# A change to a kernel

A Trainium2 kernel in Tile for eight cores. Each change is traced through the code before it is run; then its result is given, and at the end why.

## The inputs

From the reference program:

~~~python
D_MODEL = 1024
BATCH = 1
SEQ = 256
DEPTH = 2
GRID_W = 64
CTX_LEN = 256
EPS = 1e-6
NEG_INF = -1e30
W_A = 256
W_B = 256
W_C = 256
W_D = 256
D_MIX = W_A + W_B + W_C + W_D
N_GROUPS = 4
GROUP_W = D_MIX // N_GROUPS
CONV_A = 3
CONV_B = 31
CHUNK = 128
H_C = 4
DH_C = W_C // H_C
H_D = 4
DH_D = W_D // H_D
WIN_R = 8
WIN_C = 16
OFF_A = 0
OFF_B = OFF_A + 3 * W_A
OFF_C = OFF_B + 2 * W_B
OFF_D = OFF_C + 2 * W_C
OFF_KV = OFF_D + W_D
IN_COLS = OFF_D + 3 * W_D
D_FF = 2816
N_EXPERTS = 8
TOP_K = 2
D_FF_EXPERT = 3584
MOE_BLOCK = 128
N_DENSE = (DEPTH + 1) // 2
N_MOE = DEPTH // 2
kernel_name = "hybrid_headgroup_dit_moe"
_drawn_inputs = setup_float32
def setup_float32(seed: int = 0) -> dict:
    key = jax.random.key(0)
    ks = jax.random.split(key, 32)
    L = DEPTH
    def nrm(k, shape, scale):
        return jax.random.normal(k, shape, jnp.float32) * scale
    return {
        "x": nrm(ks[0], (BATCH, SEQ, D_MODEL), 1.0),
        "c": nrm(ks[1], (BATCH, D_MODEL), 1.0),
        "ctx": nrm(ks[2], (BATCH, CTX_LEN, D_MODEL), 1.0),
        "c_ctx": nrm(ks[3], (D_MODEL,), 1.0),
        "w_mod": nrm(ks[4], (L, D_MODEL, 6 * D_MODEL), 0.5 * D_MODEL ** -0.5),
        "b_mod": nrm(ks[5], (L, 6 * D_MODEL), 0.01),
        "norm1_g": 1.0 + nrm(ks[6], (L, D_MODEL), 0.1),
        "norm2_g": 1.0 + nrm(ks[7], (L, D_MODEL), 0.1),
        "w_in": nrm(ks[8], (L, D_MODEL, IN_COLS), D_MODEL ** -0.5),
        "conv_a_w": nrm(ks[9], (L, CONV_A, W_A), CONV_A ** -0.5),
        "conv_b_w": nrm(ks[10], (L, CONV_B, W_B), CONV_B ** -0.5),
        "conv_b_b": nrm(ks[11], (L, W_B), 0.02),
        "conv_ln_g": 1.0 + nrm(ks[12], (L, W_B), 0.1),
        "conv_ln_b": nrm(ks[13], (L, W_B), 0.1),
        "sgu_ln_g": 1.0 + nrm(ks[14], (L, W_C), 0.1),
        "sgu_ln_b": nrm(ks[15], (L, W_C), 0.1),
        "sgu_w": nrm(ks[16], (L, H_C, CHUNK, CHUNK), CHUNK ** -0.5),
        "sgu_b": 1.0 + nrm(ks[17], (L, H_C, CHUNK), 0.1),
        "rpb": nrm(ks[18], (L, H_D, 2 * WIN_R - 1, 2 * WIN_C - 1), 0.1),
        "group_g": 1.0 + nrm(ks[19], (L, D_MIX), 0.1),
        "w_out": nrm(ks[20], (L, D_MIX, D_MODEL), D_MIX ** -0.5),
        "ffn_w1": nrm(ks[21], (N_DENSE, D_MODEL, D_FF), D_MODEL ** -0.5),
        "ffn_w3": nrm(ks[22], (N_DENSE, D_MODEL, D_FF), D_MODEL ** -0.5),
        "ffn_w2": nrm(ks[23], (N_DENSE, D_FF, D_MODEL), D_FF ** -0.5),
        "router_w": nrm(ks[24], (N_MOE, D_MODEL, N_EXPERTS), D_MODEL ** -0.5),
        "router_b": nrm(ks[25], (N_MOE, N_EXPERTS), 0.01),
        "moe_w1": nrm(ks[26], (N_MOE, N_EXPERTS, D_MODEL, D_FF_EXPERT), D_MODEL ** -0.5),
        "moe_w3": nrm(ks[27], (N_MOE, N_EXPERTS, D_MODEL, D_FF_EXPERT), D_MODEL ** -0.5),
        "moe_w2": nrm(ks[28], (N_MOE, N_EXPERTS, D_FF_EXPERT, D_MODEL), D_FF_EXPERT ** -0.5),
        "final_g": 1.0 + nrm(ks[29], (D_MODEL,), 0.1),
    }
def setup_float32(seed=0):
    import zlib
    import numpy as np
    out = dict(_drawn_inputs(seed))
    spreads = {}
    factors = {'conv_b_b': 5.878,
     'sgu_ln_g': 3.414,
     'sgu_ln_b': 3.205,
     'sgu_b': 3.734,
     'rpb': 8.0,
     'router_b': 6.232}
    for name, (base, spread) in spreads.items():
        noise = np.random.default_rng([zlib.crc32(name.encode()), seed]).standard_normal(out[name].shape)
        drawn = base * np.exp(spread * noise) if base else spread * noise
        out[name] = __import__('jax').numpy.asarray(drawn.astype(out[name].dtype))
    for name, factor in factors.items():
        out[name] = (out[name] * factor).astype(out[name].dtype)
    return out
def setup_inputs():
    return {k: jnp.asarray(v).astype(jnp.bfloat16) for k, v in setup_float32(0).items()}
~~~

## The kernel

This version passes the check below. Parts that the changes do not touch are left out, as marked.

~~~python
from contextlib import ExitStack
import ml_dtypes
import numpy as np
import concourse.bass as bass
from concourse import mybir
from concourse.dve_ops import TENSOR_MUL_SAT
BF = mybir.dt.bfloat16
F32 = mybir.dt.float32
I32 = mybir.dt.int32
AF = mybir.ActivationFunctionType
OP = mybir.AluOpType
AX = mybir.AxisListType
ALL8 = ("core_a", "core_b", "hbm")
QUART = ("core_b", "hbm")
GROUP = [list(range(8))]
EPS = 1e-6
NEG = -1e30
FMAX = 3.4028234663852886e38
def input_shard_spec():
    return {
        "c": (None, ALL8),
        "c_ctx": (ALL8,),
# ... lines 23 to 36 left out
def _consts():
# ... lines 38 to 46 left out
    cen = np.tile(np.eye(64), (2, 1)) - 1.0 / 256
# ... lines 48 to 52 left out
def _core_table():
    t = np.zeros((8, 128, 4), np.float32)
    for r in range(8):
        t[r, :, 0] = 0.0 if r >= 4 else NEG
    return t
def kernel(tc, ins, outs):
    nc = tc.nc
    ins = {k: v[:] for k, v in ins.items()}
    V, S, T, G = nc.vector, nc.scalar, nc.tensor, nc.gpsimd
# ... lines 62 to 64 left out
    fdram = nc.inline_tensor(kf_np, name="kconstf")
# ... lines 66 to 74 left out
    ET = mybir.EngineType
    es.enter_context(tc.manual_schedule(engines={ET.SP, ET.Activation, ET.Pool}))
    LOGEXP, GELU, SILU = "natural_log_exp_and_others", "gelu_apprx_tanh_and_others", "silu_and_others"
    AR = es.enter_context(tc.sbuf_pool(name="arena", bufs=1))
    P = es.enter_context(tc.sbuf_pool(name="pers", bufs=1))
    KB = 1024
    EX = 22 * KB
    def eo(e):
        return (e % 6) * EX
    def ar(shape, dt, name, off):
        return AR.tile(shape, dt, name=name, offset=int(off))
    mixes = ExitStack()
    SCB = [mixes.enter_context(tc.sbuf_pool(name="mixs", bufs=1))]
    PS = es.enter_context(tc.psum_pool(name="ps", bufs=8))
    def psf():
        return PS.tile([128, 512], F32, name="ps", tag="ps")
    def psb():
        return PS.tile([128, 1024], BF, name="psb", tag="ps")
    cnt = [0]
    def sc(shape, dt=F32, tag=None):
        cnt[0] += 1
        return SCB[0].tile(shape, dt, name="s%d" % cnt[0], tag=tag or ("s%d" % cnt[0]))
    def sh(shape, dt, tag, nb):
        cnt[0] += 1
        a = SCB[0].tile([128, nb // 4], F32, name="s%d" % cnt[0], tag=tag)[:]
        n = int(np.prod(shape[1:]))
        if dt != F32:
            a = a.bitcast(dt)
        a = a[0:shape[0], 0:n]
        if len(shape) > 2:
            nm = ["a%d" % i for i in range(len(shape) - 1)]
            a = a.rearrange("p (%s) -> p %s" % (" ".join(nm), " ".join(nm)), **dict(zip(nm, shape[1:])))
        return a
    LP = SCB[0]
    block = [None, None, 0]
    def close_block():
        if block[0] is not None:
            block[0].__exit__(None, None, None)
            block[0] = None
    def open_block(*dsts):
        close_block()
        block[0] = tc.collective(replica_groups=GROUP, shared_outs=list(dsts), sems=len(dsts))
        block[1], block[2] = block[0].__enter__(), 0
    def exch(dst, src, **kw):
        cc = block[1]
        r = cc.sems[block[2]]
        block[2] += 1
        inc = cc.remote_dma_broadcast_einops(dst, src, remote_sem=r, **kw)
        cc.wait_inc(r, inc, acquire=[dst])
    def gather(dst, src):
        exch(dst, src, repeat="R p f -> S p R f")
    def scatter(dst, src):
        exch(dst, src, rearrange="R p (S f) -> S p R f", sizes={"S": 8})
    def warm(src, n):
        p = psf()
        for i in range(n):
            T.matmul(p[:, 0:src.shape[1]], lhsT=onesK[0:src.shape[0], :], rhs=src, start=True, stop=True)
    NWB = [512]
    epst = P.tile([128, 1], F32, name="epst")
    V.memset(epst[:], EPS)
    def rsq(dst, src, scale, p0, p1):
        n = int(np.prod(src.shape[1:]))
        t = sh([128, n], F32, "nw_v", NWB[0])[p0:p1]
        S.activation(out=t, in_=src, func=AF.Ln, scale=scale, bias=epst[p0:p1, 0:1])
        S.activation(out=dst, in_=t, func=AF.Exp, scale=-0.5)
    def gate(dst, prod):
        V.tensor_copy(dst, prod)
    def bc(ap, axis, n):
        a = ap.unsqueeze(axis)
        sh = list(a.shape)
        sh[axis] = n
        return a.to_broadcast(sh)
    LP = SCB[0]
    HF = LP.tile([128, 4096], BF, name="HF")
    HFh = [HF[:, q * 2048:q * 2048 + 2048].rearrange("p (r x) -> p r x", r=8) for q in range(2)]
    mg0 = LP.tile([128, 8, 34], F32, name="mg0")
    mg1 = LP.tile([128, 8, 20], F32, name="mg1")
    Y0 = LP.tile([128, 8, 64], BF, name="Y0")
    open_block(mg0[:], Y0[:], mg1[:], HFh[0], HFh[1])
    onesK = P.tile([128, 128], BF, name="onesK")
    V.memset(onesK[:], 1.0 / 1024.0)
    cT = P.tile([128, 2], BF, name="cT")
    kbt = P.tile([128, 960], BF, name="kbt")
# ... lines 158 to 162 left out
    X = ar([128, 4, 1024], BF, "X", 24 * KB)
# ... lines 164 to 175 left out
    H = ar([128, 8, 2, 8, 32], BF, "H", eo(5) + 14 * KB)
    WO0 = ar([128, 8, 1024], BF, "WO0", eo(3))
    WO1 = LP.tile([128, 8, 1024], BF, name="WO1")
    FO = ar([128, 8, 8, 64], BF, "FO", eo(4))
    Dp = LP.tile([128, 2, 16, 64], BF, name="Dp")
    def load_win(l, dst):
        vj = ins["w_in"][l].rearrange("(k p) (b j c) -> p k b j c", p=128, b=10, j=4)
        v = ins["w_in"][l].rearrange("(k p) n -> p k n", p=128)
        yield dst[:, :, 640:896], v[:, :, 1536:1792]
        for b in (9, 4, 5, 7, 8, 2, 3, 0, 1):
            yield dst[:, :, b * 64:b * 64 + 64], vj[:, :, b, bass.ds(j_sp, 1), :].rearrange("p k j c -> p k (j c)")
    def issue(stream, n, prod=None):
        for i in range(n):
            o, i_ = next(stream)
            if i == 0 and prod is not None:
                gate(o[0:1, 0, 0:1] if len(o.shape) == 3 else o[0:1, 0:1], prod)
            nc.sync.dma_start(out=o, in_=i_)
    V1 = ar([128, 128], BF, "V1", 32 * KB + 256)
    V2 = ar([128, 128], BF, "V2", 32 * KB + 512)
    sgub = P.tile([128, 2, 128], BF, name="sgub")
    sgug = P.tile([128, 4, 64], BF, name="sgug")
# ... lines 197 to 199 left out
    tbl = P.tile([128, 4], F32, name="tbl")
    fgr = P.tile([128, 128], BF, name="fgr")
# ... lines 202 to 209 left out
    S.activation(out=th[:], in_=cT[:], func=AF.Exp, scale=-1.0)
    V.tensor_scalar(out=th[:], in0=th[:], scalar1=1.0, scalar2=None, op0=OP.add)
    V.reciprocal(out=th[:], in_=th[:])
    slb = P.tile([128, 2], BF, name="slb")
    V.tensor_tensor(out=slb[:], in0=th[:], in1=cT[:], op=OP.mult)
# ... lines 215 to 217 left out
    identf = P.tile([128, 128], F32, name="identf")
    mp0 = P.tile([128, 34], F32, name="mp0")
    V.tensor_tensor(out=mp0[:, 32:34], in0=th[:], in1=cT[:], op=OP.mult)
# ... lines 221 to 224 left out
    slF = P.tile([128, 8, 2], BF, name="slF")
    def small_loads():
        nc.gpsimd.dma_start(out=sgub[0:1, :, :], in_=ins["sgu_b"].rearrange("l h p -> h l p"))
        nc.gpsimd.dma_start(out=sgug[:, 0:2, :], in_=ins["sgu_ln_g"].unsqueeze(0).to_broadcast([128, 2, 64]))
        nc.gpsimd.dma_start(out=sgug[:, 2:4, :], in_=ins["sgu_ln_b"].unsqueeze(0).to_broadcast([128, 2, 64]))
        for i, nm in enumerate(("conv_ln_g", "conv_ln_b", "conv_b_b")):
            nc.gpsimd.dma_start(out=V1[16 + 8 * i:24 + 8 * i, 64:128], in_=ins[nm].rearrange("l (j c) -> (l j) c", j=4))
        ggv = ins["group_g"].rearrange("l (g j c) -> g l j c", g=4, j=4)
        for h, u, g in ((0, 0, 0), (0, 1, 1), (1, 0, 3), (1, 1, 2)):
            nc.gpsimd.dma_start(out=V1[h * 8:h * 8 + 8, u * 64:u * 64 + 64], in_=ggv[g])
# ... lines 235 to 240 left out
    def load_wm_rest():
        v0 = ins["w_mod"][0].rearrange("(k p) n -> p k n", p=128)
        v1 = ins["w_mod"][1].rearrange("(k p) n -> p k n", p=128)
        for i in range(2):
            nc.sync.dma_start(out=wm2[:, i * 4:i * 4 + 4, 0:512], in_=v0[:, i * 4:i * 4 + 4, bass.ds(pid_sp * 512 + 2048, 512)])
        for i in range(4):
            nc.sync.dma_start(out=wm2[:, i * 2:i * 2 + 2, 512:1280], in_=v1[:, i * 2:i * 2 + 2, bass.ds(pid_sp * 768, 768)])
        nc.sync.dma_start(out=xo[0:32, :], in_=ins["ctx"][0, bass.ds(pid_sp * 32, 32), :])
        nc.sync.dma_start(out=xo[32:64, :], in_=ins["x"][0, bass.ds(pid_sp * 32, 32), :])
    def load_wout(l, dst):
        v = ins["w_out"][l].rearrange("(g j c) n -> c g j n", g=4, j=4)
        dv = dst[:].rearrange("p (h j) n -> p h j n", h=2)
        for h, u, g in ((0, 0, 0), (0, 1, 1), (1, 0, 3), (1, 1, 2)):
            yield dv[u * 64:u * 64 + 64, h], v[:, g]
# ... lines 255 to 257 left out
    def load_ffn():
        nc.sync.dma_start(out=F1[:], in_=ins["ffn_w1"][0].rearrange("(k p) n -> p k n", p=128))
        nc.sync.dma_start(out=F3[:], in_=ins["ffn_w3"][0].rearrange("(k p) n -> p k n", p=128))
        nc.sync.dma_start(out=F2[:, 0:2, :], in_=ins["ffn_w2"][0, 0:256, :].rearrange("(k p) n -> p k n", p=128))
        nc.sync.dma_start(out=F2[0:96, 2, :], in_=ins["ffn_w2"][0, 256:352, :])
    rw = P.tile([128, 8, 8], BF, name="rw")
    rb = P.tile([32, 8], BF, name="rb")
    def late_loads():
        nc.sync.dma_start(out=rw[:], in_=ins["router_w"][0].rearrange("(k p) n -> p k n", p=128))
        nc.sync.dma_start(out=rb[:], in_=ins["router_b"].to_broadcast([32, 8]))
        nc.sync.dma_start(out=fgr[:], in_=ins["final_g"][bass.ds(pid_sp * 128, 128)].unsqueeze(0).to_broadcast([128, 128]))
    wex = [None] * 8
    w2r = [None] * 6
    def pad(e):
        if w2r[e] is None:
            w2r[e] = ar([128, 1024], BF, "w2r_%d" % e, eo(e) + 20 * KB)
            G.memset(w2r[e][64:128, :], 0.0)
    def load_moe(e):
        w13 = ar([128, 8, 896], BF, "w13_%d" % e, eo(e))
        w2 = ar([128, 3, 1024], BF, "w2_%d" % e, eo(e) + 14 * KB)
        if e < 6:
            pad(e)
        wex[e] = (w13, w2, w2r[e % 6])
        v2 = ins["moe_w2"][0, e]
        todo = [(w2[:, 0:2], v2[0:256].rearrange("(k p) n -> p k n", p=128)), (w2[:, 2], v2[256:384]), (w2r[e % 6][0:64, :], v2[384:448])]
        v1 = ins["moe_w1"][0, e].rearrange("(k p) n -> p k n", p=128)
        v3 = ins["moe_w3"][0, e].rearrange("(k p) n -> p k n", p=128)
        todo = [(w13[:, i * 4:i * 4 + 4, 0:448], v1[:, i * 4:i * 4 + 4]) for i in range(2)] + \
            [(w13[:, i * 4:i * 4 + 4, 512:896], v3[:, i * 4:i * 4 + 4, 0:384]) for i in range(2)] + \
            [(w13[:, :, 448:512], v3[:, :, 384:448])] + todo
        for o, i_ in todo:
            yield o, i_
    stream = (x for e in range(8) for x in load_moe(e))
    def pull(n, prod=None):
        issue(stream, n, prod)
    ident = kbt[:, 0:128]
    jrev = kbt[:, 128:256]
# ... lines 295 to 299 left out
    one1 = P.tile([128, 64], BF, name="one1")
    V.memset(one1[:], 1.0)
    modv = P.tile([128, 96, 2], F32, name="modv")
    def tvec(rows, n, name):
        pt = psb()
        T.transpose(pt[:, 0:128], rows[:], ident[:])
        o = P.tile([128, n], F32, name=name)
        V.tensor_copy(o[:], pt[:, 0:n])
        return o
    sel2 = LP.tile([128, 64], BF, name="sel2")
    V.tensor_tensor(out=sel2[:], in0=ident[:, 0:64], in1=ident[:, 64:128], op=OP.add)
    swT = P.tile([128, 2, 128], BF, name="swT")
    bm = P.tile([128, 2, 2, 256], BF, name="bm")
    VT1 = P.tile([128, 40], F32, name="VT1")
    VT2 = P.tile([128, 38], F32, name="VT2")
    VT2b = P.tile([128, 32], BF, name="VT2b")
    cbb = P.tile([128, 2], F32, name="cbb")
# ... lines 317 to 319 left out
    for i in range(4):
# ... lines 321 to 325 left out
        elif i % 2 == 0:
            S.activation(out=junk[:], in_=X[:, i], func=AF.Square, accum_out=ss[:, i:i + 1])
        else:
            V.scalar_tensor_tensor(out=junk2[:], in0=X[:, i], scalar=1.0, in1=X[:, i], op0=OP.mult, op1=OP.mult,
                                   accum_out=ss[:, i:i + 1])
# ... lines 331 to 334 left out
        V.tensor_scalar(out=drs[:, i], in0=ident, scalar1=rs[:, i:i + 1], scalar2=None, op0=OP.mult)
    VT0 = tvec(V0, 128, "VT0")
    V.tensor_reduce(out=modv[:, 0:16, :].rearrange("p m s -> p (m s)"), in_=mg0[:, :, 0:32].rearrange("p r x -> p x r"), axis=AX.X, op=OP.add)
    V.tensor_tensor(out=modv[:, 0:16, :], in0=modv[:, 0:16, :], in1=bc(VT0[:, 0:16], 2, 2), op=OP.add)
    modb = P.tile([128, 96, 2], BF, name="modb")
    gs = P.tile([128, 4, 8, 2], F32, name="gs")
    def make_gs(i, chunk, grow):
        V.scalar_tensor_tensor(out=gs[:, i], in0=modv[:, chunk * 8:chunk * 8 + 8, :], scalar=1.0,
                               in1=bc(VT0[:, grow:grow + 8], 2, 2), op0=OP.add, op1=OP.mult)
    make_gs(0, 1, 96)
    gate(wm2[0:1, 0, 0:1], mg0[0:1, 0, 0:1])
    load_wm_rest()
    wout0 = load_wout(0, WO0)
    issue(wout0, 2)
    p2_ = psb()
    T.transpose(p2_[:, 0:128], V2[:], ident[:])
    S.activation(out=VT2b[:], in_=p2_[:, 0:32], func=AF.Copy, scale=0.5)
    S.copy(out=VT2[:], in_=p2_[:, 0:38])
    for l in range(2):
        G.tensor_tensor(out=Dp[:, l], in0=bc(sel2[:], 1, 16), in1=bc(VT2b[:, l * 16:l * 16 + 16], 2, 64), op=OP.mult)
    for d in range(8):
# ... lines 356 to 358 left out
        for s in range(2):
            o = H[:, d, s, :, :]
            i_ = pt[:, s * 256:s * 256 + 256].rearrange("p (r t) -> p r t", r=8)
            if s == 0 or d % 4 == 3:
                V.tensor_scalar(out=o, in0=i_, scalar1=gs[:, 0, d, s:s + 1], scalar2=modv[:, d, s:s + 1], op0=OP.mult, op1=OP.add)
            else:
                S.activation(out=o, in_=i_, func=AF.Identity, scale=gs[:, 0, d, s:s + 1], bias=modv[:, d, s:s + 1])
    def prep_cols():
        p1 = psb()
        T.transpose(p1[:, 0:128], V1[:], ident[:])
        V.tensor_copy(VT1[:], p1[:, 0:40])
        for l in range(2):
            V.tensor_copy(cbb[64:128, l:l + 1], VT1[64:128, bass.ds(j_v + (32 + 4 * l), 1)])
    def windows(a):
        return bass.AP(a.tensor, a.offset, [list(a.ap[0]), [31, 4], [1, 64]])
    def prep_layer(l):
        pt = psb()
        T.transpose(pt[:, 0:128], sguw[:, l], ident[:])
        V.tensor_copy(swT[:, l], pt[:, 0:128])
        for qt in range(2):
            pb = psf()
            T.matmul(pb[:, 0:256], lhsT=jrev[:], rhs=windows(brev[:, l, (3 - 2 * qt) * 31:(3 - 2 * qt) * 31 + 64]), start=True, stop=False)
            T.matmul(pb[:, 0:256], lhsT=ident[:], rhs=bc(maskc, 1, 4), start=False, stop=True)
            S.activation(out=bm[:, l, qt, :], in_=pb[:, 0:256], func=AF.Identity, bias=(tbl[:, 0:1] if l == 0 else 0.0))
    glp = P.tile([128, 288], BF, name="glp")
    V.memset(glp[:], 0.0)
    cxp = LP.tile([64, 258], F32, name="cxp")
    V.memset(cxp[:], 0.0)
    def mixer(l, WI, yT, prep=()):
        own = (lambda k: H[:, k, bass.ds(own_pe, 1)].rearrange("p a r t -> p (a r t)")) if l == 0 else (lambda k: H[:, k, 1].rearrange("p r t -> p (r t)"))
        ownt = (lambda k, tt: H[:, k, bass.ds(own_pe, 1), tt * 4:tt * 4 + 4, :].rearrange("p a r t -> p (a r t)")) if l == 0 else (
            lambda k, tt: H[:, k, 1, tt * 4:tt * 4 + 4, :].rearrange("p r t -> p (r t)"))
        pr = [None] * 4
        def pairs(i):
            c0 = 448 if i == 3 else i * 128
            pr[i] = psf()
            for k in range(8):
                T.matmul(pr[i][:, 0:256], lhsT=WI[:, k, c0:c0 + 128], rhs=own(k), start=(k == 0), stop=(k == 7))
# ... lines 397 to 411 left out
        S.activation(out=ug[64:128, :], in_=pr[2][64:128, 0:256], func=AF.Gelu_apprx_tanh)
        tg = sh([128, 256], F32, "x1", 1024)
        S.activation(out=tg[64:128, :], in_=pr[2][0:64, 0:256], func=AF.Tanh, scale=0.5)
# ... lines 415 to 418 left out
        V.tensor_scalar(out=qT[:], in0=pr[3][0:64, 0:256], scalar1=0.125, scalar2=None, op0=OP.mult)
        S.copy(out=kT[:, 0:256], in_=pr[3][64:128, 0:256])
# ... lines 421 to 437 left out
        PT = sh([128, 4, 256], BF, "y3", 2048)
        for qt in range(2):
            S.activation(out=Pb[:, qt, :], in_=Sp[qt][:], func=AF.Exp, bias=mx[:, qt:qt + 1], accum_out=sm[:, qt:qt + 1])
        V.scalar_tensor_tensor(out=glp[64:128, 15:271], in0=tg[64:128, :], scalar=1.0, in1=pr[1][64:128, 0:256], op0=OP.add, op1=OP.mult)
# ... lines 442 to 446 left out
        S.copy(out=cg[:], in_=pr[0][64:128, 0:256])
        cxp_ = cxp
        V.tensor_tensor(out=cxp_[:, 1:257], in0=cg[:], in1=pr[1][0:64, 0:256], op=OP.mult)
# ... lines 450 to 453 left out
        S.activation(out=cb[:], in_=cxp_[:, 2:258], func=AF.Copy, scale=wa[:, 2:3])
# ... lines 455 to 467 left out
        V.tensor_tensor(out=vn[:], in0=vn[:], in1=bc(sgug[:, l, :], 1, 2), op=OP.mult)
        V.tensor_tensor(out=vnb[:], in0=vn[:], in1=bc(sgug[:, 2 + l, :], 1, 2), op=OP.add)
# ... lines 470 to 479 left out
        V.reciprocal(out=sm[:], in_=sm[:])
        rh = sc([128, 2, 2], BF, "rh")
        V.tensor_copy(rh[:, 0, :], sm[:])
        V.tensor_tensor(out=rh[:, 1, :], in0=sm[:], in1=rh[:, 0, :], op=OP.subtract)
# ... lines 484 to 494 left out
        S.activation(out=yT[64:128, :, 0, :], in_=pb[64:128, 0:256].rearrange("p (r t) -> p r t", r=8), func=AF.Identity, bias=cbb[64:128, l:l + 1])
        V.scalar_tensor_tensor(out=ca[:], in0=cxp_[:, 1:257], scalar=wa[:, 1:2], in1=ca[:], op0=OP.mult, op1=OP.add)
        V.tensor_tensor(out=yT[0:64, :, 0, :], in0=ca[:].rearrange("p (r t) -> p r t", r=8),
                        in1=pr[0][0:64, 0:256].rearrange("p (r t) -> p r t", r=8), op=OP.mult)
        V.tensor_tensor(out=yT[64:128, :, 1, :], in0=ug[64:128, :].rearrange("p (r t) -> p r t", r=8),
                        in1=pcx[64:128, 0:256].rearrange("p (r t) -> p r t", r=8), op=OP.mult)
# ... lines 501 to 503 left out
        V.tensor_tensor(out=yT[0:64, :, 1, :], in0=po[0:64, 0:256].rearrange("p (r t) -> p r t", r=8),
                        in1=dn[:].rearrange("p (r t) -> p r t", r=8), op=OP.mult)
    W = 144
    glq = P.tile([128, 162], BF, name="glq")
    V.memset(glq[:], 0.0)
    cxq = P.tile([64, 162], F32, name="cxq")
    V.memset(cxq[:], 0.0)
    def mixer_half(l, WI, yT):
        lat = lambda k: H[:, k, 1].rearrange("p r t -> p (r t)")
        pr = [None] * 4
        def pairs(i):
            pr[i] = psf()
            for k in range(8):
                T.matmul(pr[i][:, 0:W], lhsT=WI[:, k, i * 128:i * 128 + 128], rhs=lat(k)[:, bass.ds(own_pe * 112, W)], start=(k == 0), stop=(k == 7))
# ... lines 518 to 525 left out
        S.activation(out=vg[:], in_=tm[:, 0:256], func=AF.Gelu_apprx_tanh)
        V.bn_stats(out=st[:], in_=vg[:])
        V.bn_aggr(out=mv[:], in_=st[:])
        ug = sc([128, W], F32, "ug")
        S.activation(out=ug[64:128, :], in_=pr[2][64:128, 0:W], func=AF.Gelu_apprx_tanh)
        tg = sh([128, W], F32, "x1", 1024)
        S.activation(out=tg[64:128, :], in_=pr[2][0:64, 0:W], func=AF.Tanh, scale=0.5)
# ... lines 533 to 538 left out
        V.tensor_scalar(out=qT[:], in0=p3[0:64, bass.ds(own_v * 128, 128)], scalar1=0.125, scalar2=None, op0=OP.mult)
        S.copy(out=kT[:, 0:256], in_=p3[64:128, 0:256])
# ... lines 541 to 550 left out
        V.tensor_reduce(out=mx[:], in_=Sp[:], axis=AX.X, op=OP.max, negate=True)
        Pb = sh([128, 512], BF, "y2", 2048)
        PT = sh([128, 4, 128], BF, "y3", 2048)
        S.activation(out=Pb[:], in_=Sp[:], func=AF.Exp, bias=mx[:], accum_out=sm[:])
        V.scalar_tensor_tensor(out=glq[64:128, bass.ds(own_v * (-16) + 17, W)], in0=tg[64:128, :], scalar=1.0, in1=pr[1][64:128, 0:W], op0=OP.add, op1=OP.mult)
# ... lines 556 to 560 left out
        S.copy(out=cg[:], in_=pr[0][64:128, 0:W])
        V.tensor_tensor(out=cxq[:, bass.ds(own_v * (-16) + 16, W)], in0=cg[:], in1=pr[1][0:64, 0:W], op=OP.mult)
# ... lines 563 to 565 left out
        S.activation(out=cb[:], in_=cxq[:, 17:145], func=AF.Copy, scale=wa[:, 2:3])
        V.scalar_tensor_tensor(out=ca[:], in0=cxq[:, 15:143], scalar=wa[:, 0:1], in1=cb[:], op0=OP.mult, op1=OP.add)
        vn = sc([128, 64], F32, "vn")
        vnb = sc([128, 64], BF, "vnb")
        V.tensor_scalar(out=vn[:], in0=vg[:, bass.ds(j_v * 64, 64)], scalar1=mv[:, 0:1], scalar2=rv[:], op0=OP.subtract, op1=OP.mult)
        V.tensor_tensor(out=vn[:], in0=vn[:], in1=sgug[:, l, :], op=OP.mult)
        V.tensor_tensor(out=vnb[:], in0=vn[:], in1=sgug[:, 2 + l, :], op=OP.add)
# ... lines 573 to 581 left out
        S.copy(out=vk[:].rearrange("p a b -> p (a b)"), in_=pv[:, 0:256])
# ... lines 583 to 585 left out
        V.reciprocal(out=sm[:], in_=sm[:])
        rh = sc([128, 2], BF, "rh")
        V.tensor_copy(rh[:, 0:1], sm[:])
        V.tensor_tensor(out=rh[:, 1:2], in0=sm[:], in1=rh[:, 0:1], op=OP.subtract)
# ... lines 590 to 599 left out
        T.matmul(o, lhsT=vnb[:], rhs=swT[:, l, :], start=True, stop=False)
        T.matmul(o, lhsT=one1[0:1, :], rhs=sgub[0:1, l, :], start=False, stop=True)
        r4 = lambda a: a.rearrange("p (r t) -> p r t", r=4)
        V.scalar_tensor_tensor(out=ca[:], in0=cxq[:, 16:144], scalar=wa[:, 1:2], in1=ca[:], op0=OP.mult, op1=OP.add)
        V.tensor_tensor(out=yT[0:64, 0:4, 0, :], in0=r4(ca[:]), in1=r4(pr[0][0:64, bass.ds(own_v * 16, 128)]), op=OP.mult)
# ... lines 605 to 608 left out
    def merge(l, Y, WO, s0):
        ns = 2 - s0
        N = ns * 32
# ... lines 612 to 629 left out
        def squares(h):
            V.tensor_tensor(out=sq[:, h].rearrange("p j (s t) -> p s j t", s=ns), in0=Yv[:, :, :, h, :], in1=Yv[:, :, :, h, :], op=OP.mult)
            for j in range(4):
                T.matmul(pg[:, h * N:h * N + N], lhsT=blk[:], rhs=sq[:, h, j, :], start=(j == 0), stop=(j == 3))
        def scaled(h):
            rsq(rg[:, h], pg[:, h * N:h * N + N], 1.0, 0, 128)
            for j in range(4):
                c = h * 8 + l * 4 + j
                V.scalar_tensor_tensor(out=yn[:, h, j, :].rearrange("p (s t) -> p s t", s=ns), in0=Yv[:, :, j, h, :], scalar=VT1[:, c:c + 1],
                                       in1=rg[:, h].rearrange("p (s t) -> p s t", s=ns), op0=OP.mult, op1=OP.mult)
            for d in range(8):
                for j in range(4):
                    T.matmul(po[:, d * N:d * N + N], lhsT=WO[:, h * 4 + j, d * 128:d * 128 + 128], rhs=yn[:, h, j, :],
                             start=(h == 1 and j == 0 and d == 0), stop=(h == 0 and j == 3 and d == 7))
# ... lines 644 to 657 left out
        scaled(0)
        residual(l, po, 2, s0)
    def residual(l, po, chunk, s0):
        ns = 2 - s0
        tmp = sh([128, 8, ns, 32], F32, "y1", 2048)
        g = modv[:, l * 48 + chunk * 8:l * 48 + chunk * 8 + 8, s0:2]
        V.tensor_tensor(out=tmp[:], in0=po[:, 0:8 * ns * 32].rearrange("p (d s t) -> p d s t", d=8, s=ns), in1=bc(g, 3, 32), op=OP.mult)
        V.tensor_tensor(out=xT[:, :, s0:2, :], in0=xT[:, :, s0:2, :], in1=tmp[:], op=OP.add)
    def norm_mod(gi, chunk, s0, dst, nwarm=0):
        ns = 2 - s0
        N = ns * 32
        sq = sh([128, 8, ns, 32], BF, "x1", 1024)
        S.activation(out=sq[:], in_=xT[:, :, s0:2, :], func=AF.Square)
        p = psf()
        for d in range(8):
# ... lines 673 to 675 left out
        low = dst.dtype == BF
        dt = BF if low else F32
        r = sh([128, ns, 32], dt, "xr", 256)
        rsq(r.rearrange("p s t -> p (s t)"), p[:, 0:N], 1.0, 0, 128)
        t = sh([128, 8, ns, 32], dt, "y2", 2048)
        V.tensor_tensor(out=t[:], in0=xT[:, :, s0:2, :], in1=bc(gs[:, gi, :, s0:2], 3, 32), op=OP.mult)
        V.tensor_tensor(out=t[:], in0=t[:], in1=bc(r[:], 1, 8), op=OP.mult)
        for q in range(2):
            V.tensor_tensor(out=dst[:, q * 4:q * 4 + 4], in0=t[:, q * 4:q * 4 + 4],
                            in1=bc((modb if low else modv)[:, chunk * 8 + q * 4:chunk * 8 + q * 4 + 4, s0:2], 3, 32), op=OP.add)
    yT = P.tile([128, 8, 2, 32], BF, name="yT")
    hb = LP.tile([128, 8, 2, 32], BF, name="hb")
    S.preload_act_table_set(GELU)
    mixer(0, WI0, yT, [prep_cols, lambda: prep_layer(0)])
    V.tensor_copy(slF[:], mg0[:, :, 32:34])
    pm1 = psf()
    for m in range(10):
        for k in range(8):
            T.matmul(pm1[:, 2 * m:2 * m + 2], lhsT=wm2[:, k, m * 128:m * 128 + 128], rhs=slF[:, k, :], start=(k == 0), stop=(k == 7))
    mp1 = P.tile([128, 20], F32, name="mp1")
    V.tensor_copy(mp1[:], pm1[:, 0:20])
    scatter(Y0[:], yT[:].rearrange("p r h t -> p (r h t)"))
    gather(mg1[:], mp1[:])
    for l, a0, a1, t0 in ((0, 0, 8, 16), (1, 8, 20, 48)):
        n = (a1 - a0) // 2
        V.tensor_tensor(out=modv[:, t0:t0 + 8 * n, :].rearrange("p (r m) s -> p r m s", r=8), in0=mg1[:, :, a0:a1].rearrange("p r (m s) -> p r m s", s=2),
                        in1=bc(VT0[:, t0:t0 + 8 * n].rearrange("p (r m) -> p r m", r=8), 3, 2), op=OP.add)
    V.tensor_copy(modb[:], modv[:])
    make_gs(1, 4, 112)
    make_gs(2, 7, 104)
    make_gs(3, 10, 120)
    xT = P.tile([128, 8, 2, 32], F32, name="xT")
    pt = psb()
    for d in range(8):
        T.transpose(pt[:, d * 64:d * 64 + 64], xo[:, d * 128:d * 128 + 128], ident[0:64, 0:64])
    S.copy(out=xT[:].rearrange("p d s t -> p (d s t)"), in_=pt[:, 0:512])
    issue(wout0, 2, yT[0:1, 0, 1, 0:1])
    load_ffn()
    win1 = load_win(1, WI1)
    issue(win1, 5)
    merge(0, Y0, WO0, 0)
    norm_mod(1, 3, 0, hb[:], 9)
    S.preload_act_table_set(SILU)
    for q in range(2):
        gather(HFh[q], hb[:, q * 4:q * 4 + 4].rearrange("p d s t -> p (d s t)"))
    Y1 = LP.tile([128, 8, 64], BF, name="Y1")
    FR = ar([128, 4096], BF, "FR", eo(2))
    FOf = FO[:].rearrange("p a b c -> p (a b c)")
    FRf = FR[:]
    pieces = []
    for d0, nd in ((0, 6), (6, 2)):
        lo, hi = d0 * 512, (d0 + nd) * 512
        pieces.append((d0, nd, FOf[:, lo:hi], FRf[:, lo:hi].rearrange("p (r x) -> p r x", r=8)))
    htm = P.tile([128, 2, 1024], BF, name="htm")
    GT = P.tile([128, 2, 8], F32, name="GT")
    XD = P.tile([128, 8, 32], F32, name="XD")
    one2 = P.tile([128, 128], BF, name="one2")
    V.memset(one2[:], 1.0)
    Hq = [H[:, q * 4:q * 4 + 4].rearrange("p d s r t -> p (d s) r t") for q in range(2)]
    open_block(pieces[0][3], pieces[1][3], Hq[0], Hq[1], Y1[:], htm[:], GT[:], XD[:])
    load_win_gate = hb[0:1, 7, 1, 31:32]
    issue(win1, 5, load_win_gate)
    issue(load_wout(1, WO1), 4)
    nc.sync.dma_start(out=identf[:], in_=fdram[:, 0:128])
    late_loads()
    npull = [0]
    def pulls(n, prod=None):
        pull(n, prod)
        npull[0] += n
    pulls(6)
    prep_layer(1)
    hid = ar([128, 3, 512], BF, "hid", eo(4) + 17 * KB)
    pab = [psf() for _ in range(6)]
    for q in range(2):
        for m in range(3):
            w = 128 if m < 2 else 96
            for i, F in enumerate((F1, F3)):
                for k in range(q * 4, q * 4 + 4):
                    T.matmul(pab[2 * m + i][0:w, :], lhsT=F[:, k, m * 128:m * 128 + w], rhs=HFh[q][:, :, (k % 4) * 64:(k % 4) * 64 + 64],
                             start=(k == 0), stop=(k == 7))
    for m in range(3):
        w = 128 if m < 2 else 96
        t1 = sh([128, 512], F32, "y3", 2048)
        S.activation(out=t1[0:w], in_=pab[2 * m][0:w, :], func=AF.Silu)
        V.tensor_tensor(out=hid[0:w, m, :], in0=t1[0:w], in1=pab[2 * m + 1][0:w, :], op=OP.mult)
    for d0, nd, fo_, hf_ in pieces:
        fv = fo_.rearrange("p (r e x) -> p r e x", r=8, e=nd)
        for d in range(d0, d0 + nd):
            p = psf()
            for m in range(3):
                w = 128 if m < 2 else 96
                T.matmul(p[:], lhsT=F2[0:w, m, d * 128:d * 128 + 128], rhs=hid[0:w, m, :], start=(m == 0), stop=(m == 2))
            (V.tensor_copy if d % 2 else S.copy)(out=fv[:, :, d - d0, :], in_=p[:].rearrange("p (r x) -> p r x", r=8))
    S.preload_act_table_set(LOGEXP)
    for d0, nd, fo_, hf_ in pieces:
        scatter(hf_, fo_)
    warm(pieces[1][2][:, 512:1024], 13)
    pulls(7, FOf[0:1, 4095:4096])
    pr_ = psf()
    for d0, nd, fo_, hf_ in pieces:
        for r in range(8):
            T.matmul(pr_[:, d0 * 64:(d0 + nd) * 64], lhsT=ident[:], rhs=hf_[:, r], start=(r == 0), stop=(r == 7))
    residual(0, pr_, 5, 0)
    norm_mod(2, 6, 0, hb[:], 10)
    S.preload_act_table_set(GELU)
    for q in range(2):
        exch(Hq[q], hb[:, q * 4:q * 4 + 4].rearrange("p d s t -> p (d s) t"), repeat="R p x t -> S p x R t")
    pulls(10, hb[0:1, 7, 1, 31:32])
    mixer_half(1, WI1, yT)
    rwf = LP.tile([128, 8, 8], F32, name="rwf")
    S.copy(out=rwf[:], in_=rw[:])
    shr = ar([32, 1024], F32, "shr", eo(5))
    lb = LP.tile([32, 8], F32, name="lb")
    scatter(Y1[:], yT[:].rearrange("p r h t -> p (r h t)"))
    pulls(11, yT[0:1, 7, 1, 31:32])
    pad(5)
    Y1s = LP.tile([128, 8, 64], BF, name="Y1s")
    V.tensor_copy(Y1s[:, 4:8, :], Y1[:, bass.ds(own_v * 4, 4), :])
    shc = lambda d: modv[:, 72 + d, 1:2].to_broadcast([128, 32])
    for q in range(2):
        p = psf()
        for d in range(4):
            T.matmul(p[0:32, d * 128:d * 128 + 128], lhsT=shc(q * 4 + d), rhs=identf[:, 0:128], start=True, stop=True)
        S.copy(out=shr[:, q * 512:q * 512 + 512], in_=p[0:32, :])
    p = psf()
    for d in range(8):
        T.matmul(p[0:32, 0:8], lhsT=shc(d), rhs=rwf[:, d, :], start=(d == 0), stop=(d == 7))
    V.tensor_tensor(out=lb[:], in0=p[0:32, 0:8], in1=rb[:], op=OP.add)
    merge(1, Y1s, WO1, 1)
    xg = P.tile([128, 8, 32], F32, name="xg")
    xgb = P.tile([128, 8, 32], BF, name="xgb")
    sq2 = sh([128, 8, 32], BF, "x1", 1024)
    S.activation(out=sq2, in_=xT[:, :, 1, :], func=AF.Square)
    V.tensor_tensor(out=xg[:], in0=xT[:, :, 1, :], in1=bc(gs[:, 3, :, 1], 2, 32), op=OP.mult)
    V.tensor_copy(xgb[:], xg[:])
    pl = psf()
    for d in range(8):
        T.matmul(pl[0:32, 0:1], lhsT=sq2[:, d, :], rhs=onesK[:, 0:1], start=(d == 0), stop=(d == 7))
    rt = sc([32, 1])
    rsq(rt[:], pl[0:32, 0:1], 1.0, 0, 32)
    pl2 = psf()
    for d in range(8):
        T.matmul(pl2[0:32, 0:8], lhsT=xg[:, d, :], rhs=rwf[:, d, :], start=(d == 0), stop=(d == 7))
    hbt = P.tile([32, 1024], BF, name="hbt")
    pts = [psb(), psb()]
    for q in range(2):
        for d in range(4):
            T.transpose(pts[q][0:32, d * 128:d * 128 + 128], xgb[:, q * 4 + d, :], ident[:])
    for q in range(2):
        V.scalar_tensor_tensor(out=hbt[:, q * 512:q * 512 + 512], in0=pts[q][0:32, 0:512], scalar=rt[:], in1=shr[:, q * 512:q * 512 + 512],
                               op0=OP.mult, op1=OP.add)
    exch(htm[:], hbt[:], repeat="R (p h) f -> S (R p) h f", sizes={"h": 2})
    lg = sc([32, 8])
    V.scalar_tensor_tensor(out=lg[:], in0=pl2[0:32, 0:8], scalar=rt[:], in1=lb[:], op0=OP.mult, op1=OP.add)
    top = sc([32, 8])
    V.max(out=top[:], in_=lg[:])
# ... lines 832 to 835 left out
    ge = P.tile([32, 8], F32, name="ge")
    V.scalar_tensor_tensor(out=ge[:], in0=lg[:], scalar=top[:, 1:2], in1=ex[:], op0=OP.is_ge, op1=OP.mult)
    exch(GT[:], ge[:], repeat="R (p h) e -> S (R p) h e", sizes={"h": 2})
    warm(hbt[:, 512:1024], 5)
    xl = P.tile([128, 8, 32], F32, name="xl")
    V.tensor_copy(xl[:], xT[:, :, 1, :])
    mixes.close()
    MP = es.enter_context(tc.sbuf_pool(name="moes", bufs=1))
    SCB[0] = MP
    NWB[0] = 32
    tsl = [MP.tile([128, 256], BF, name="tsl%d" % i) for i in range(4)]
    ye = [MP.tile([128, 8, 256], BF, name="ye%d" % i) for i in range(1)]
    hds = [MP.tile([128, 4, 256], BF, name="hds%d" % i) for i in range(2)]
    for t in hds:
        G.memset(t[64:128, 3, :], 0.0)
    for t in ye:
        G.memset(t[:], 0.0)
    scatter(XD[:], xl[:].rearrange("p d t -> p (d t)"))
    S.preload_act_table_set(SILU)
    pull(48 - npull[0], ge[0:1, 0:1])
    mskf = sc([128, 16])
    V.tensor_scalar(out=mskf[:], in0=GT[:].rearrange("p h e -> p (h e)"), scalar1=0.0, scalar2=None, op0=OP.is_gt)
    msk = sc([128, 16], BF)
    V.tensor_copy(msk[:], mskf[:])
    pcol = psf()
    T.matmul(pcol[:, 0:16], lhsT=kbt[:, 832:960], rhs=msk[:], start=True, stop=False)
# ... lines 862 to 866 left out
    cti = MP.tile([1, 8], I32, name="cti")
# ... lines 868 to 871 left out
    Sel = MP.tile([128, 8, 2, 256], BF, name="Sel")
    for e in range(8):
        for tt in range(2):
            (V if e < 2 else G).tensor_scalar(out=Sel[:, e, tt, :], in0=iota1, scalar1=pcs[:, tt * 8 + e:tt * 8 + e + 1],
                                              scalar2=mskf[:, tt * 8 + e:tt * 8 + e + 1], op0=OP.is_equal, op1=OP.mult)
    yC = MP.tile([128, 8, 768], BF, name="yC")
    def dispatch(e):
        n = nc.values_load(cti[0:1, e:e + 1], engines=[ET.PE, ET.Activation, ET.DVE], min_val=1, max_val=256)
        q = 2 * (e % 2)
        shp = T.shape_register(q)
        T.move_shape([shp], [[(1, n)]])
        sha, sha2 = S.shape_register(q), S.shape_register(q + 1)
        S.move_shape([sha, sha2], [[(1, n)], [(1, n), (256, 2)]])
        shv, shv2 = V.shape_register(q), V.shape_register(q + 1)
        V.move_shape([shv, shv2], [[(1, n)], [(1, n), (256, 2)]])
        xg = MP.tile([128, 8, 256], BF, name="xg%d" % e, tag="xg", bufs=2)
        for k2 in range(4):
            p = psf()
            for i in range(2):
                k = k2 * 2 + i
                for tt in range(2):
                    T.matmul(p[:, i * 256:i * 256 + 256].shape_from_register(shp), lhsT=htm[:, tt, k * 128:k * 128 + 128],
                             rhs=Sel[:, e, tt, :].shape_from_register(shp), start=(tt == 0), stop=(tt == 1))
            S.activation(out=xg[:, k2 * 2:k2 * 2 + 2, :].shape_from_register(sha2), in_=p[:].rearrange("p (a b) -> p a b", a=2).shape_from_register(sha2), func=AF.Copy)
        return shp, sha, sha2, shv, shv2, xg
    nxt = dispatch(0)
    for e in range(8):
        w13, w2, w2l = wex[e]
        shp, sha, sha2, shv, shv2, xg = nxt
        hd = hds[e % 2]
        for m in range(4):
            p = psf()
            for i, c0 in enumerate((m * 128, 512 + m * 128) if m < 3 else (384,)):
                for k in range(8):
                    T.matmul(p[:, i * 256:i * 256 + 256].shape_from_register(shp), lhsT=w13[:, k, c0:c0 + 128],
                             rhs=xg[:, k, :].shape_from_register(shp), start=(k == 0), stop=(k == 7))
            h1 = 128 if m < 3 else 64
            t = tsl[m] if m < 3 else tsl[m][64:128, :]
            ui = p[:, 256:512] if m < 3 else p[64:128, 0:256]
            S.activation(out=t[:, :].shape_from_register(sha), in_=p[0:h1, 0:256].shape_from_register(sha), func=AF.Silu)
            V.custom_op(TENSOR_MUL_SAT, out=hd[0:h1, m, :].shape_from_register(shv), in0=ui.shape_from_register(shv),
                        in1=t[:, :].shape_from_register(shv), s0=FMAX, s1=-FMAX)
            if m == 3:
                sti = MP.tile([1, 1], I32, name="sti%d" % e)
                V.tensor_scalar(out=sti[0:1, :], in0=hd[0:1, 3, 0:1], scalar1=0.0, scalar2=stb[0:1, e:e + 1], op0=OP.mult, op1=OP.add)
        if e < 7:
            nxt = dispatch(e + 1)
        yt = ye[0]
        stt = nc.values_load(sti[0:1, 0:1], engines=[ET.DVE], min_val=0, max_val=512)
        pd = [psf() for _ in range(4)]
        def down(d2, ms):
            for m in ms:
                for i in range(2):
                    d = d2 * 2 + i
                    T.matmul(pd[d2][:, i * 256:i * 256 + 256].shape_from_register(shp), lhsT=(w2[:, m, d * 128:d * 128 + 128] if m < 3 else w2l[:, d * 128:d * 128 + 128]),
                             rhs=hd[:, m, :].shape_from_register(shp), start=(m == 0 and i == 0), stop=(m == 3 and i == 1))
        if e < 7:
            for d2 in range(4):
                down(d2, range(3))
        for d2 in range(4):
            down(d2, range(4) if e == 7 else (3,))
            p = pd[d2]
            o, i_ = yt[:, d2 * 2:d2 * 2 + 2, :], p[:].rearrange("p (a b) -> p a b", a=2)
            S.activation(out=o.shape_from_register(sha2), in_=i_.shape_from_register(sha2), func=AF.Copy)
            if e == 7:
                V.tensor_copy(yC[:, d2 * 2:d2 * 2 + 2, bass.ds(stt, 256)], o)
        if e < 7:
            V.tensor_copy(yC[:, :, bass.ds(stt, 256)], yt[:])
        if e < 2:
            pull(8)
        if e == 0:
            pg2 = sc([128, 2, 2, 8])
            V.tensor_tensor(out=pg2[:, 0], in0=pcs[:, 0:16].rearrange("p (a b) -> p a b", a=2), in1=bc(stb[:], 1, 2), op=OP.add)
            V.tensor_tensor(out=pg2[:, 0], in0=pg2[:, 0], in1=mskf[:].rearrange("p (a b) -> p a b", a=2), op=OP.mult)
            V.tensor_copy(pg2[:, 1], GT[:])
            shi = sc([128, 2])
# ... lines 948 to 963 left out
            SGg = MP.tile([128, 2, 1024], BF, name="SGg")
# ... lines 965 to 970 left out
            for tt in range(2):
                for h in range(2):
                    dst = SGt[:, tt, h * 256:h * 256 + 256]
                    s1, s2 = (sh2[:, 0, tt:tt + 1], sh2[:, 1, tt:tt + 1]) if h else (shi[:, tt:tt + 1], slo[:, tt:tt + 1])
                    sa = sc([128, 256], BF, "sga")
                    G.tensor_scalar(out=sa[:], in0=iota1, scalar1=s1, scalar2=ghi[:, tt:tt + 1], op0=OP.is_equal, op1=OP.mult)
                    G.tensor_scalar(out=dst, in0=iota1, scalar1=s2, scalar2=glo[:, tt:tt + 1], op0=OP.is_equal, op1=OP.mult)
                    G.tensor_tensor(out=dst, in0=dst, in1=sa[:], op=OP.add)
        if e == 4:
            LS = ar([128, 8, 512], BF, "LS", eo(2))
            FA = ar([128, 8, 130], F32, "FA", eo(2) + 16 * KB)
# ... lines 982 to 985 left out
            dg2 = MP.tile([128, 128], BF, name="dg2")
# ... lines 987 to 994 left out
    def half(q):
        for b in range(2 * q, 2 * q + 2):
            for r in range(8):
                T.matmul(py[q][:, (b % 2) * 128:(b % 2) * 128 + 128], lhsT=LSh[q][:, r, (b % 2) * 128:(b % 2) * 128 + 128], rhs=dg2[:], start=(r == 0), stop=(r == 7))
        V.tensor_copy(yv[:, 2 * q:2 * q + 2].rearrange("p a b -> p (a b)"), py[q][:, 0:256])
    def slots_to_tokens(q):
        for b in range(2 * q, 2 * q + 2):
            for tt in range(2):
                T.matmul(pz[:, tt * 128:tt * 128 + 128], lhsT=Sg[:, b, tt * 128:tt * 128 + 128], rhs=yv[:, b, :], start=(b == 0 and tt == 0), stop=(b == 3 and tt == 1))
# ... lines 1004 to 1008 left out
    Xtm = MP.tile([128, 2, 128], F32, name="Xtm")
# ... lines 1010 to 1042 left out
~~~

## The check

Each version is built for the chip and then run in the instruction-level simulator with its race detector on. The run must end, and the outputs must be finite and agree with the reference within bounds. A version can fail by a data race, a semaphore race, a deadlock, NaN or inf, wrong values, a read of memory that it has not written, or a refusal by the build. The simulator fills memory that was never written with NaN and refuses most reads of bytes that still belong to an earlier tile. Tile gives a tile its slot at its first write; tiles of one tag take their slots in the order in which the code first writes them, while other ready work may be reordered; a deadlock over slots is found when the kernel is built.

## Change 1, to the kernel above

~~~diff
--- before.py
+++ after.py
@@ -282,9 +282,7 @@
         todo = [(w2[:, 0:2], v2[0:256].rearrange("(k p) n -> p k n", p=128)), (w2[:, 2], v2[256:384]), (w2r[e % 6][0:64, :], v2[384:448])]
         v1 = ins["moe_w1"][0, e].rearrange("(k p) n -> p k n", p=128)
         v3 = ins["moe_w3"][0, e].rearrange("(k p) n -> p k n", p=128)
-        todo = [(w13[:, i * 4:i * 4 + 4, 0:448], v1[:, i * 4:i * 4 + 4]) for i in range(2)] + \
-            [(w13[:, i * 4:i * 4 + 4, 512:896], v3[:, i * 4:i * 4 + 4, 0:384]) for i in range(2)] + \
-            [(w13[:, :, 448:512], v3[:, :, 384:448])] + todo
+        todo = [(w13[:, i * 4:i * 4 + 4, c0:c0 + 448], v[:, i * 4:i * 4 + 4]) for c0, v in ((0, v1), (448, v3)) for i in range(2)] + todo
         for o, i_ in todo:
             yield o, i_
     stream = (x for e in range(8) for x in load_moe(e))
@@ -346,6 +344,8 @@
     load_wm_rest()
     wout0 = load_wout(0, WO0)
     issue(wout0, 2)
+    nc.sync.dma_start(out=identf[:], in_=fdram[:, 0:128])
+    late_loads()
     p2_ = psb()
     T.transpose(p2_[:, 0:128], V2[:], ident[:])
     S.activation(out=VT2b[:], in_=p2_[:, 0:32], func=AF.Copy, scale=0.5)
@@ -688,13 +688,14 @@
     S.preload_act_table_set(GELU)
     mixer(0, WI0, yT, [prep_cols, lambda: prep_layer(0)])
     V.tensor_copy(slF[:], mg0[:, :, 32:34])
+    scatter(Y0[:], yT[:].rearrange("p r h t -> p (r h t)"))
+    issue(wout0, 2, yT[0:1, 0, 1, 0:1])
     pm1 = psf()
     for m in range(10):
         for k in range(8):
             T.matmul(pm1[:, 2 * m:2 * m + 2], lhsT=wm2[:, k, m * 128:m * 128 + 128], rhs=slF[:, k, :], start=(k == 0), stop=(k == 7))
     mp1 = P.tile([128, 20], F32, name="mp1")
     V.tensor_copy(mp1[:], pm1[:, 0:20])
-    scatter(Y0[:], yT[:].rearrange("p r h t -> p (r h t)"))
     gather(mg1[:], mp1[:])
     for l, a0, a1, t0 in ((0, 0, 8, 16), (1, 8, 20, 48)):
         n = (a1 - a0) // 2
@@ -709,7 +710,6 @@
     for d in range(8):
         T.transpose(pt[:, d * 64:d * 64 + 64], xo[:, d * 128:d * 128 + 128], ident[0:64, 0:64])
     S.copy(out=xT[:].rearrange("p d s t -> p (d s t)"), in_=pt[:, 0:512])
-    issue(wout0, 2, yT[0:1, 0, 1, 0:1])
     load_ffn()
     win1 = load_win(1, WI1)
     issue(win1, 5)
@@ -736,8 +736,6 @@
     load_win_gate = hb[0:1, 7, 1, 31:32]
     issue(win1, 5, load_win_gate)
     issue(load_wout(1, WO1), 4)
-    nc.sync.dma_start(out=identf[:], in_=fdram[:, 0:128])
-    late_loads()
     npull = [0]
     def pulls(n, prod=None):
         pull(n, prod)
@@ -770,7 +768,7 @@
     for d0, nd, fo_, hf_ in pieces:
         scatter(hf_, fo_)
     warm(pieces[1][2][:, 512:1024], 13)
-    pulls(7, FOf[0:1, 4095:4096])
+    pulls(6, FOf[0:1, 4095:4096])
     pr_ = psf()
     for d0, nd, fo_, hf_ in pieces:
         for r in range(8):
@@ -787,7 +785,7 @@
     shr = ar([32, 1024], F32, "shr", eo(5))
     lb = LP.tile([32, 8], F32, name="lb")
     scatter(Y1[:], yT[:].rearrange("p r h t -> p (r h t)"))
-    pulls(11, yT[0:1, 7, 1, 31:32])
+    pulls(10, yT[0:1, 7, 1, 31:32])
     pad(5)
     Y1s = LP.tile([128, 8, 64], BF, name="Y1s")
     V.tensor_copy(Y1s[:, 4:8, :], Y1[:, bass.ds(own_v * 4, 4), :])
@@ -813,14 +811,14 @@
         T.matmul(pl[0:32, 0:1], lhsT=sq2[:, d, :], rhs=onesK[:, 0:1], start=(d == 0), stop=(d == 7))
     rt = sc([32, 1])
     rsq(rt[:], pl[0:32, 0:1], 1.0, 0, 32)
-    pl2 = psf()
-    for d in range(8):
-        T.matmul(pl2[0:32, 0:8], lhsT=xg[:, d, :], rhs=rwf[:, d, :], start=(d == 0), stop=(d == 7))
     hbt = P.tile([32, 1024], BF, name="hbt")
     pts = [psb(), psb()]
     for q in range(2):
         for d in range(4):
             T.transpose(pts[q][0:32, d * 128:d * 128 + 128], xgb[:, q * 4 + d, :], ident[:])
+    pl2 = psf()
+    for d in range(8):
+        T.matmul(pl2[0:32, 0:8], lhsT=xg[:, d, :], rhs=rwf[:, d, :], start=(d == 0), stop=(d == 7))
     for q in range(2):
         V.scalar_tensor_tensor(out=hbt[:, q * 512:q * 512 + 512], in0=pts[q][0:32, 0:512], scalar=rt[:], in1=shr[:, q * 512:q * 512 + 512],
                                op0=OP.mult, op1=OP.add)
@@ -852,7 +850,7 @@
         G.memset(t[:], 0.0)
     scatter(XD[:], xl[:].rearrange("p d t -> p (d t)"))
     S.preload_act_table_set(SILU)
-    pull(48 - npull[0], ge[0:1, 0:1])
+    pull(42 - npull[0], ge[0:1, 0:1])
     mskf = sc([128, 16])
     V.tensor_scalar(out=mskf[:], in0=GT[:].rearrange("p h e -> p (h e)"), scalar1=0.0, scalar2=None, op0=OP.is_gt)
     msk = sc([128, 16], BF)
@@ -901,9 +899,10 @@
         hd = hds[e % 2]
         for m in range(4):
             p = psf()
-            for i, c0 in enumerate((m * 128, 512 + m * 128) if m < 3 else (384,)):
+            wv = w13[:].rearrange("p k (a c) -> p k a c", a=2)
+            for i in range(2 if m < 3 else 1):
                 for k in range(8):
-                    T.matmul(p[:, i * 256:i * 256 + 256].shape_from_register(shp), lhsT=w13[:, k, c0:c0 + 128],
+                    T.matmul(p[:, i * 256:i * 256 + 256].shape_from_register(shp), lhsT=(wv[:, k, i, m * 128:m * 128 + 128] if m < 3 else wv[:, k, :, 384:448]),
                              rhs=xg[:, k, :].shape_from_register(shp), start=(k == 0), stop=(k == 7))
             h1 = 128 if m < 3 else 64
             t = tsl[m] if m < 3 else tsl[m][64:128, :]
@@ -938,7 +937,7 @@
         if e < 7:
             V.tensor_copy(yC[:, :, bass.ds(stt, 256)], yt[:])
         if e < 2:
-            pull(8)
+            pull(7)
         if e == 0:
             pg2 = sc([128, 2, 2, 8])
             V.tensor_tensor(out=pg2[:, 0], in0=pcs[:, 0:16].rearrange("p (a b) -> p a b", a=2), in1=bc(stb[:], 1, 2), op=OP.add)
~~~

### Trace

1. Hunks, in the diff's order.
 - `load_moe`: the five `w13` loads become four. w1 stays at columns 0:448, and w3 lands at 448:896.
 - `identf` and `late_loads()` move up to follow the first `issue(wout0, 2)`.
 - `scatter(Y0...)` and the second `issue(wout0, 2, ...)` move ahead of the `pm1` matmuls.
 - The old places of those lines are deleted.
 - `pulls(7)` becomes 6 and `pulls(11)` becomes 10.
 - `pl2` moves after the `pts` transposes (tag `ps`).
 - `pull(48 - npull[0])` becomes 42.
 - The expert matmul reads weights through `wv`.
 - `pull(8)` becomes 7 for e = 0 and 1.

2. Weight layout. Does each matmul still read the same columns of w1 and w3? `wv` splits 896 into a=2, c=448.
 - For m=0, i=0 it reads 0:128 of w1; i=1 reads 448:576, which is w3 0:128.
 - For m=2 it reads 256:384 of w1, and 704:832, which is w3 256:384.
 - For m=3, `wv[:, k, :, 384:448]` reads 384:448 and 832:896, so output partitions 0:64 are w1's tail and 64:128 are w3's tail.
 - The unchanged consumer takes `p[0:64, 0:256]` for Silu and `p[64:128, 0:256]` as `ui`, which matches.
 The loads cover 0:448 and 448:896 for k 0:4 and 4:8, so every column is written before it is read. The values agree.

3. Is the m=3 stationary operand legal? It is [128, 2, 64]: dim 0 steps one row over 128 partitions, and the later dims step 448 and 1 elements inside the row, ending at 895. The Trainium skill's SBUF page takes partitions from dim 0 alone and makes later dims element steps, which this respects. It has 128 columns, the array's width. The skill does not name a rule that stationary columns must be one run; its weight-load step range of -1,023 to 1,024 concerns a fast path, and 448 lies inside it. The moving operand and the 256-column output are as before. No printed line objects, though builder acceptance of a two-free-dim `lhsT` remains the residual risk.

4. Does the generator hold enough items? Each expert now yields 4+3=7, so eight give 56. The pulls are 6+6+10+10=32, then 42-32=10, then 7+7=14, totalling 56. Six experts are fully issued before the loop, and experts 6 and 7 go out after e=0 and e=1. No `StopIteration` arises and no load is missing.

5. Which buffer does each pull now touch?
 - Items 0-5: e0's four w13 pieces and both w2 pieces.
 - Items 6-11: `w2r_0`, e1's four w13 pieces, and `w2[:, 0:2]`.
 - Items 12-21: e1 5 and 6, all of e2, and e3's first piece.
 - Items 22-31: e3's other six and e4's first four.
 - Items 32-41: e4's last three and all of e5.
 Gate shapes: items 6 and 12 are 2-D, items 22 and 32 are 3-D, and `issue` handles both. Row 0 of `w2r_0` is inside the DMA's 0:64 and outside the memset's 64:128, so the DMA overwrites the gate element.

6. New early write one: `w2_1` at `eo(1)+14 KB`, 36 to 42 KB, now follows the FO gate instead of the hb gate. Could a live tile be there? X spans 24 to 32 KB, V1 and V2 end below 33 KB, and FR is 44 to 52 KB. Some arena tiles are declared on left-out lines. Any FFN weights are read before FO's last piece is written, and Tile makes the first write wait for an overlapped tile's release. In the printed code it closes.

7. New early write two: item 21 writes `w13_3` at `eo(3)`, 66 to 80 KB, before `mixer_half`; `pad(3)` also runs there on Pool, at 86 to 88 KB. WO0 holds 66 to 82 KB. Could it still be needed, or could a queue block itself? WO0's last reader is `merge(0, Y0, WO0, 0)`, far earlier; layer 1 uses WO1. If WI1 sat under item 21, SP would wait for `mixer_half`, but WI1 is being loaded while WO0 is still awaited by merge 0, so sharing that range is implausible; its declaration is left out. WO0's reads need no later SP load. `pad(3)`'s 86 to 88 KB has no printed earlier occupant. H's tail is under `pad(5)`, which keeps its place after `mixer_half`. This suspicion finds no cycle in the printed lines.

8. Early constant loads. `identf`, `rw`, `rb` and `fgr` are tiles of `P`, declared above the new call, and `late_loads` is defined above it. Their printed readers, `rwf`, `lb` and the `shr` matmuls, come later in the code and depend on the same tiles. `fdram` and `pid_sp` exist earlier. Left-out lines might use `identf` as scratch; no printed line does.

9. Collective order. `open_block(mg0, Y0, mg1, HFh[0], HFh[1])` gives five semaphores, and `exch` takes the next index. Y0's scatter is still index 1 and `gather(mg1...)` index 2, identically on all cores. `yT` is finished by `mixer` before the scatter by data dependence, and its next writer is `mixer_half`. The moved `pm1` matmuls neither read nor write Y0 or yT. Closed by unchanged indices.

10. The second `issue(wout0, 2, ...)` gates on `yT[0:1, 0, 1, 0:1]`, a `mixer` product, and writes partitions of WO0 read only by merge 0. On SP it still follows `load_wm_rest` and precedes `load_ffn`. `slF` and `wm2`, which `pm1` needs, do not depend on that gate. No cycle.

11. PSUM order: `pl`, `pts[0]`, `pts[1]`, `pl2`, each in its own slot of eight. `hbt` needs `pts` and `rt`, and `rt` needs only `pl`. `lg` reads `pl2` afterwards, with `rt` and `lb`. The transposes need `xgb` and `ident`, both written earlier. `pl2` starts with `start=(d == 0)` in a bank of its own, so the zero region that the skill's PSUM page describes holds no other group. Nothing waits backwards.

12. Experts 6 and 7: `pull(7)` at e=0 overwrites `eo(0)` after expert 0's matmuls, both earlier in the code. `w2r[0]` and `w2r[1]` are reused, rows 64:128 staying zero. The count of seven covers each expert whole.

13. Weighing: every traced place closes. The riskiest new accesses are item 21 into `eo(3)`, closed by WO0's last read in `merge(0, Y0, WO0, 0)`, and the split `lhsT`, closed by its 128 in-row columns. What remains is builder acceptance of that operand and hidden arena tiles. The forecast is a pass.

Verdict before the run: it passes the check (chance of passing: 83 in 100).

### Result

The version was refused by the build.

~~~text
AssertionError: matmul: the stationary operand (lhsT) lowers to [[7168, 128], [448, 2], [1, 64]], which must be a [K, M] pattern with exactly one free dimension (got 3 dims including the partition dim); slice or rearrange lhsT so its free dims merge (the compiler back end: "RHS AP can only have one free dimension")
~~~

## Trying a fix

Step 3 raised the split `lhsT` and step 13 kept builder acceptance of it as a risk; it is the fault. `wv[:, k, :, 384:448]` lowers to [448, 2], [1, 64]: w3's tail starts 448 columns after w1's, so the free dims cannot merge. Each tail needs its own one-run matmul, into partitions 0:64 and 64:128, keeping the four loads.

~~~diff
--- before.py
+++ after.py
@@ -901,7 +901,9 @@
             p = psf()
             wv = w13[:].rearrange("p k (a c) -> p k a c", a=2)
-            for i in range(2 if m < 3 else 1):
+            for i in range(2):
+                wc = 128 if m < 3 else 64
+                mo = p[:, i * 256:i * 256 + 256] if m < 3 else p[i * 64:i * 64 + 64, 0:256]
                 for k in range(8):
-                    T.matmul(p[:, i * 256:i * 256 + 256].shape_from_register(shp), lhsT=(wv[:, k, i, m * 128:m * 128 + 128] if m < 3 else wv[:, k, :, 384:448]),
+                    T.matmul(mo.shape_from_register(shp), lhsT=wv[:, k, i, m * 128:m * 128 + wc],
                              rhs=xg[:, k, :].shape_from_register(shp), start=(k == 0), stop=(k == 7))
             h1 = 128 if m < 3 else 64
~~~

Every expert `lhsT` now has one free run of 128 or 64 columns. For m = 3 the two groups write partitions 0:64 and 64:128, separate quadrants of one bank, so neither `start` clears the other's written-bits, and the consumers read the same places. The new risk is a register-shaped output at partition 64. The count of 56 items holds; the earlier write into `eo(3)` and left-out arena tiles remain the larger doubt. Chance of passing: 84 in 100.

The patched version was refused by the build.

~~~text
   AssertionError: this matmul with shape_from_register operands is refused. Verified on hardware, with 128 partitions in rhs and in out at tile_position (0, 0): bf16 without a perf_mode; fp8 DoubleRow / DoubleRowSwInterleave without is_transpose. Got perf_mode=None, rhs dtype bfloat16, 128 partitions in rhs and 64 in out at (0, 0), is_transpose=false on TRN2
~~~

### A second try, on top of the first

The first try's cause was right: the one-free-dimension refusal is gone. Its patch fell short. It split m = 3 into outputs `p[i * 64:i * 64 + 64, 0:256]`, and the build refuses these beside `shape_from_register(shp)`: the message asks for 128 partitions in `rhs` and in `out` at (0, 0), and this one has 128 and 64. So a repair has to supply a stationary operand with one free run and 128 columns. In `w13`, w1's tail is 384:448 and w3's tail is 832:896. The run 384:512 puts w1's tail on partitions 0:64, and 768:896 puts w3's tail on 64:128. With the two results in the two column halves of `p`, as for m < 3, `ui` must read `p[64:128, 256:512]`. This keeps the four loads and every count.

~~~diff
--- before.py
+++ after.py
@@ -900,14 +900,11 @@
         for m in range(4):
             p = psf()
-            wv = w13[:].rearrange("p k (a c) -> p k a c", a=2)
-            for i in range(2):
-                wc = 128 if m < 3 else 64
-                mo = p[:, i * 256:i * 256 + 256] if m < 3 else p[i * 64:i * 64 + 64, 0:256]
+            for i, c0 in enumerate((m * 128, 448 + m * 128) if m < 3 else (384, 768)):
                 for k in range(8):
-                    T.matmul(mo.shape_from_register(shp), lhsT=wv[:, k, i, m * 128:m * 128 + wc],
+                    T.matmul(p[:, i * 256:i * 256 + 256].shape_from_register(shp), lhsT=w13[:, k, c0:c0 + 128],
                              rhs=xg[:, k, :].shape_from_register(shp), start=(k == 0), stop=(k == 7))
             h1 = 128 if m < 3 else 64
             t = tsl[m] if m < 3 else tsl[m][64:128, :]
-            ui = p[:, 256:512] if m < 3 else p[64:128, 0:256]
+            ui = p[:, 256:512] if m < 3 else p[64:128, 256:512]
             S.activation(out=t[:, :].shape_from_register(sha), in_=p[0:h1, 0:256].shape_from_register(sha), func=AF.Silu)
             V.custom_op(TENSOR_MUL_SAT, out=hd[0:h1, m, :].shape_from_register(shv), in0=ui.shape_from_register(shv),
~~~

Every expert matmul now has the form that m < 3 already had in the passing kernel: a 128-column run, 128 output partitions, register-shaped columns. The Silu still reads w1's tail at `p[0:64, 0:256]`; w3's head on partitions 64:128 there is never read. The columns end at 896, inside `w13`. The second group starts after the first has ended, so the shared bank is safe. What remains is the earlier write into `eo(3)`, hidden arena tiles and any further build rule. Chance of passing: 87 in 100.

The patched version passed the check.

The pass confirms that a one-run, 128-column `lhsT` with 128 output partitions is accepted and that the values agree; the patched version was not run on a chip. It cures the fault for the check. It keeps the four loads and gives up the shared m = 3 group: sixteen matmuls stand where eight did, and half of each one's output partitions go unread. No run tested the other hunks alone.

## Why change 1 failed

The rule comes from the build: without a DoubleRow `perf_mode`, a matmul's `lhsT` is a [K, M] pattern with one free dimension, and the two free dims here merge only if the outer step equals the inner extent, 64. Before the change, w3's tail was loaded directly after w1's, so `c0` 384 read one run. The first try met a second rule: beside register shapes, `rhs` and `out` each need 128 partitions.

On a chip. The build refuses this version, so no program exists and nothing reaches a chip.

The trace in hindsight. Step 3 went wrong. It set out the pattern correctly, "the later dims step 448 and 1 elements inside the row", then closed because the SBUF page's partition rule held and "It has 128 columns, the array's width". Legal addressing does not make a pattern a legal stationary operand. Finding no rule against the pattern served as permission, and the weight-load step range it cited is about one column step. Step 13 repeated the error when it called the split `lhsT` "closed by its 128 in-row columns".

The sentence "No printed line objects" passed over a printed hint. The deleted load `(w13[:, :, 448:512], v3[:, :, 384:448])` kept the two tails adjacent. In the printed code only the m = 3 operand reads that load's columns, so a fifth load was spent on making it one run. Steps 3 and 13 did name builder acceptance as a remaining risk, but the forecast gave it too little weight. The pull counts in steps 4 and 5 recount correctly, and the patched version passes with them.

To carry over. When a change re-slices a matmul's `lhsT`, lower it to [step, count] pairs and require the free dims to merge into one; a column total of 128 does not show that. If a removed load kept two pieces adjacent, ask which operand needed them adjacent. When a change or a repair touches a matmul that has register shapes, keep 128 partitions in `rhs` and in `out`, at tile position (0, 0).
